# A change to a kernel

A Trainium2 kernel in raw Bass. Each change is traced through the code before it is run; then its result is given, and at the end why.

## The inputs

From the reference program:

~~~python
D_MODEL = 1024
BATCH = 1
SEQ = 1024
DEPTH = 2
DEC_BATCH = 8
DEC_SEQ = 1
PAST_LEN = 4096
PAGE_SIZE = 128
HEAD_DIM = 64
ROT_DIM = HEAD_DIM // 4
ROPE_THETA = 500000.0
DILATED_GROUPS = ((128, 1), (512, 4), (2048, 16))
N_GROUPS_A = len(DILATED_GROUPS)
N_HEADS_A = D_MODEL // HEAD_DIM
N_HEADS_B = D_MODEL // HEAD_DIM
N_KV_HEADS_B = 2
GQA_B = N_HEADS_B // N_KV_HEADS_B
WINDOW_B = 128
BLOCK_B = 128
D_FF = 2816
CONV_W = 3
N_MIXERS = 2
N_LAYERS_A = (DEPTH + 1) // 2
N_LAYERS_B = DEPTH // 2
ALPHA = (2.0 * DEPTH) ** 0.25
BETA = (8.0 * DEPTH) ** -0.25
LN_EPS = 1e-5
NEG_INF = -1e30
SCALE = 1.0 / math.sqrt(HEAD_DIM)
kernel_name = "hybrid_dilated_swa_sink_convffn_step"
~~~

## The kernel

This version passes the check below. Parts that the changes do not touch are left out, as marked.

~~~python
import math
from contextlib import ExitStack
import numpy as np
import concourse.bass as bass
from concourse import mybir
F32 = mybir.dt.float32
F32R = mybir.dt.float32r
ALU = mybir.AluOpType
ACT = mybir.ActivationFunctionType
AX_X = mybir.AxisListType.X
P = 128
D = 1024
SEQ = 1024
# ... lines 14 to 16 left out
HD = 64
# ... lines 18 to 23 left out
NKV_B = 2
GQA_B = NH // NKV_B
# ... lines 26 to 28 left out
SCALE = 1.0 / math.sqrt(HD)
BIG = 1e30
KT = D // P
PAIRS = NH // 2
QT = SEQ // P
FT = DFF // P
CHUNKS = ((0, 352), (352, 352), (704, T - 704))
# ... lines 36 to 38 left out
def f32(ap):
    return ap.bitcast(F32)
def need(eng, sem, count):
    if isinstance(count, int) and count <= 0:
        return
    eng.wait_ge(sem, count)
# ... lines 45 to 61 left out
def product(pe, out, w_hi, w_lo, x_hi, x_lo, first, last):
    pe.matmul(out, w_hi, x_hi, start=first, stop=False)
    pe.matmul(out, w_hi, x_lo, start=False, stop=False)
    return pe.matmul(out, w_lo, x_hi, start=False, stop=last)
# ... lines 66 to 87 left out
        def sb(name, shape, dt=F32):
            return ctx.enter_context(nc.sbuf_tensor("a_" + name, shape, dt))
        def ps(name):
            return ctx.enter_context(nc.psum_tensor("a_" + name, [P, 512], F32))
# ... lines 92 to 94 left out
        w_hi = sb("w_hi", [P, 2, KT, P], F32R)
        w_lo = sb("w_lo", [P, 2, KT, P], F32R)
        kq_hi = sb("kq_hi", [P, 2, 2, SEQ], F32R)
        kq_lo = sb("kq_lo", [P, 2, 2, SEQ], F32R)
        v_hi = sb("v_hi", [P, QT, P], F32R)
        v_lo = sb("v_lo", [P, QT, P], F32R)
        vt = sb("vt", [P, T])
        vraw = sb("vraw", [P, 512])
        cos = sb("cos", [P, T])
        sin = sb("sin", [P, T])
        mask = sb("mask", [P, 2 * P])
        mask3 = sb("mask3", [P, P])
        ident = sb("ident", [P, P])
        ev = sb("ev", [P, 2, CW])
# ... lines 109 to 111 left out
        sp = sb("sp", [P, 2, 2 * P])
        pt_hi = sb("pt_hi", [P, 4 * P], F32R)
        pt_lo = sb("pt_lo", [P, 4 * P], F32R)
# ... lines 115 to 126 left out
        gb = [ps(f"gemm{i}") for i in range(2)]
        s_bank = [ps(f"scores{i}") for i in range(2)]
        pt_bank = ps("probsT")
        pv_bank = ps("pv")
# ... lines 131 to 133 left out
        s_const, s_xin, s_xhi, s_xlo, s_sel = (sem(x) for x in ("const", "xin", "xhi", "xlo", "selr"))
        w_in = [sem("w_in0"), sem("w_in1")]
        s_whi, s_wlo, s_gemm, s_evac = (sem(x) for x in ("whi", "wlo", "gemm", "evac"))
        s_shuf, s_t1, s_t2, s_qp, s_kqhi, s_kqlo = (sem(x) for x in ("shuf", "t1", "t2", "qp", "kqhi", "kqlo"))
        kq_out = [sem("kq_out0"), sem("kq_out1")]
        s_vout, s_vtr, s_vev, s_vhi, s_vlo = (sem(x) for x in ("vout", "vtr", "vev", "vhi", "vlo"))
        s_scores, s_masked, s_probs, s_ptr, s_pthi, s_ptlo, s_pv, s_oev = (
            sem(x) for x in ("scores", "masked", "probs", "ptr", "pthi", "ptlo", "pv", "oev"))
# ... lines 142 to 218 left out
            def body(it, k):
                m = Item(it, k)
                for t in range(9):
                    if m.attends:
                        roll(it, 9 * k + t)
                    if m.attends and t == 0:
                        need(sp_e, s_evac, m.n(9, 9))
                        sp_e.dma_start(dram["vT"][m.g][span(m.p(P), P), :], vt[:, :]).then_inc(s_vout, 16)
                    if m.projects and t in (1, 4, 7):
                        c3 = t // 3 + 3
                        if not (isinstance(it, int) and m.n1(3, c3) >= NB):
                            need(sp_e, s_wlo, m.n1(3, c3 - 1))
                            load_block(m.n1(3, c3), m.parity(3, c3))
                    if m.projects and t - 1 in (0, 1, 2, 5):
                        s = t - 1
                        off, width = CHUNKS[s % 3]
                        need(sp_e, s_qp, m.n1(6, s + 1))
                        if s < 3:
                            sp_e.dma_start(dram["kT"][m.g1][span(m.p1(P), P), off:off + width],
                                           qp[:, s % 2, 0:width]).then_inc(kq_out[s % 2], 16)
                        else:
                            sp_e.dma_start(dram["q_s"][m.g1][span(m.p1(P), P), :],
                                           qp[:, s % 2, width - NS:width]).then_inc(kq_out[s % 2], 16)
                    if m.attends and m.merges and m.g == 0 and t == 2:
                        send_stats(m.p())
                    if m.attends and m.merges and m.g == 2 and t == 0:
                        store_merged(span(m.p(P, -P), P), 1 - m.set, m.p(8))
# ... lines 246 to 568 left out
def trunk(nc, x_hi, x_lo, dram, layer):
# ... lines 570 to 572 left out
    with ctx:
        def sb(name, shape, dt=F32):
            return ctx.enter_context(nc.sbuf_tensor(f"t{layer}_" + name, shape, dt))
# ... lines 576 to 582 left out
        w_hi = sb("w_hi", [P, 2, KT * P], F32R)
        w_lo = sb("w_lo", [P, 2, KT * P], F32R)
# ... lines 585 to 598 left out
        bias = sb("bias", [P, KT])
# ... lines 600 to 602 left out
        s_const, s_oin, s_ohi, s_olo, s_set = (sem(x) for x in ("const", "oin", "ohi", "olo", "set"))
# ... lines 604 to 698 left out
            def split(b, nk):
                act.wait_ge(w_in[b.mod(4)], b.div(4, 1, 16))
                need(act, s_blk, b.val(-1))
                act.copy(w_hi[:, b.mod(2), 0:nk * P], raw[:, b.mod(4), 0:nk * P]).then_inc(s_whi, 1)
# ... lines 703 to 784 left out
            def split(b, nk):
                need(pool, s_whi, b.val(1))
                pool.tensor_tensor(w_lo[:, 1, 0:nk * P], raw[:, b.mod(4), 0:nk * P],
                                   f32(w_hi[:, 1, 0:nk * P]), ALU.subtract).then_inc(s_wlo[1], 1)
# ... lines 789 to 843 left out
        def _(dve):
            def split(b, nk):
                need(dve, s_whi, b.val(1))
                dve.tensor_tensor(w_lo[:, 0, 0:nk * P], raw[:, b.mod(4), 0:nk * P],
                                  f32(w_hi[:, 0, 0:nk * P]), ALU.subtract).then_inc(s_wlo[0], 1)
# ... lines 849 to 873 left out
            def chain(c, m, i, ins):
                steps = 2 if c < NCH - 1 else 3
                ins.then_inc(s_cv, 1)
                need(dve, s_cv, m * steps + (2 * FT * c + i + 1))
            def convolve(c, m, mp):
# ... lines 879 to 885 left out
                if c == NCH - 1:
# ... lines 887 to 891 left out
                    ins = dve.scalar_tensor_tensor(out=s, in0=st(1), scalar=tap(m, 1), in1=s,
# ... lines 893 to 896 left out
                    ins = dve.scalar_tensor_tensor(out=s, in0=gbuf[:, mp, 2 + k:2 + n], scalar=tap(m, 2), in1=s,
# ... lines 898 to 901 left out
                else:
                    chain(c, m, 0, ins)
                    ins = dve.scalar_tensor_tensor(out=a, in0=gbuf[:, mp, 1:1 + k], scalar=tap(m, 1), in1=a,
# ... lines 905 to 933 left out
            def hook(l, i):
# ... lines 935 to 937 left out
                if i == 1:
                    need(dve, s_mean, l + 1)
                    mean = mean_bank[:, 0:n].unsqueeze(1).broadcast_to((P, KT, n))
                    dve.tensor_tensor(zz, zz, mean, ALU.subtract).then_inc(s_zc, 1)
                if i in (2, 3):
# ... lines 943 to 945 left out
                    dve.tensor_reduce(sums2[:, half, 0:n], sq[:, :, 0:n].rearrange("p m t -> p t m"),
                                      op=ALU.add, axis=AX_X).then_inc(s_red, 1)
                if i == 4:
                    need(dve, s_sd, l + 1)
                    dve.reciprocal(rstd[:, 0:n], rstd[:, 0:n]).then_inc(s_rstd, 1)
                    need(dve, s_rstd, l + 1)
                    dve.tensor_tensor(zz, zz, rstd[:, 0:n].unsqueeze(1).broadcast_to((P, KT, n)),
                                      ALU.mult).then_inc(s_norm, 1)
                if i == 7 and not (final and l >= NCH):
                    need(dve, s_y, KT * (l + 1))
                    dve.tensor_tensor(x_lo[:, :, off:off + n], zz, f32(x_hi[:, :, off:off + n]),
                                      ALU.subtract).then_inc(s_ln, 1)
            walk(dve, slot, hook, lambda: residual("d", NCH - 1, KT - 1))
        @block.tensor
        def _(pe):
            def slot(kind, c, m, j, b):
                off, n = CHUNKS[c]
# ... lines 963 to 966 left out
                if kind == "o":
# ... lines 968 to 971 left out
                    xh, xl = ((lambda kt, x=x: x[:, 8 * (c % 2) + kt, 0:n]) for x in (h_hi, h_lo))
                elif kind in "gu":
# ... lines 974 to 981 left out
                    xh, xl = ((lambda kt, x=x: x[:, kt, off:off + n]) for x in (x_hi, x_lo))
                else:
# ... lines 984 to 990 left out
                    xh, xl = ((lambda kt, x=x: x[:, k0 + kt, 0:n]) for x in (h_hi, h_lo))
                for kt in range(nk):
                    cols = slice(kt * P, (kt + 1) * P)
                    last = product(pe, out[:, 0:n], w_hi[:, wp, cols], w_lo[:, wp, cols], xh(kt), xl(kt),
                                   first and kt == 0, last_block and kt == nk - 1)
                last.then_inc(s_blk, 1)
            def hook(l, i):
                n = CHUNKS[l % NCH][1]
# ... lines 999 to 1011 left out
def mixer_b(nc, x_hi, x_lo, dram):
    ctx = ExitStack()
    sems = []
    with ctx:
        def sb(name, shape, dt=F32):
            return ctx.enter_context(nc.sbuf_tensor("b_" + name, shape, dt))
        def ps(name):
            return ctx.enter_context(nc.psum_tensor("b_" + name, [P, 512], F32))
        def sem(name):
            return semaphore(nc, "b_" + name, sems)
        raw = sb("raw", [P, 2, KT * P])
        w_hi = sb("w_hi", [P, 2, KT * P], F32R)
        w_lo = sb("w_lo", [P, 2, KT * P], F32R)
        k_hi = sb("k_hi", [P, NKV_B, SEQ], F32R)
        k_lo = sb("k_lo", [P, NKV_B, SEQ], F32R)
        q_hi = sb("q_hi", [P, 2, SEQ], F32R)
        q_lo = sb("q_lo", [P, 2, SEQ], F32R)
        v_hi = sb("v_hi", [P, NKV_B, QT, 2, HD], F32R)
        v_lo = sb("v_lo", [P, NKV_B, QT, 2, HD], F32R)
        vt = sb("vt", [P, T])
        vraw = sb("vraw", [P, 4, NKV_B, HD])
        cos = sb("cos", [P, T])
        sin = sb("sin", [P, T])
        mask = sb("mask", [P, 2 * P])
        ident = sb("ident", [P, P])
        ev = sb("ev", [P, 2, CW])
# ... lines 1038 to 1058 stand in the diff
        s_whi, s_wlo, s_gemm, s_evac = (sem(x) for x in ("whi", "wlo", "gemm", "evac"))
        s_shuf, s_t1, s_t2, s_qp, s_rhi, s_rlo = (sem(x) for x in ("shuf", "t1", "t2", "qp", "rhi", "rlo"))
        r_out = [sem("r_out0"), sem("r_out1")]
        s_vout, s_vtr, s_vev, s_vhi, s_vlo = (sem(x) for x in ("vout", "vtr", "vev", "vhi", "vlo"))
        (s_scores, s_masked, s_min, s_shift, s_probs, s_es, s_den, s_rden, s_normed, s_ptr, s_pthi, s_ptlo, s_pv,
         s_oev) = (sem(x) for x in ("scores", "masked", "min", "shift", "probs", "es", "den", "rden",
# ... lines 1065 to 1088 stand in the diff
        def _(sp_e):
            def load(b):
                need(sp_e, s_wlo, b - 1)
                sp_e.dma_start(raw[:, b % 2], dram["w_b"][b]).then_inc(w_in[b % 2], 16)
            def store(r):
                off, width = CHUNKS[r % 3]
                need(sp_e, s_qp, r + 1)
                if r < 6:
                    rows = slice(HD * (r // 3), HD * (r // 3) + HD)
                    sp_e.dma_start(dram["kT_b"][rows, off:off + width], qp[0:HD, r % 2, 0:width]
                                   ).then_inc(r_out[r % 2], 16)
                elif r % 3 == 2:
# ... lines 1101 to 1141 stand in the diff
                act.wait_ge(w_in[b % 2], 16 * (b // 2 + 1))
                need(act, s_gemm, 3 * (b - 1))
                act.copy(w_hi[:, b % 2], raw[:, b % 2]).then_inc(s_whi, 1)
            def evacuate(c):
                b, ch = divmod(c, 3)
# ... lines 1147 to 1158 stand in the diff
                n = min(width, SEQ - off)
# ... lines 1160 to 1219 stand in the diff
                need(pool, s_t1, r + 1)
                need(pool, s_t2, r + 1)
# ... lines 1222 to 1250 stand in the diff
            def split(b):
                need(dve, s_whi, b + 1)
                dve.tensor_tensor(w_lo[:, b % 2], raw[:, b % 2], f32(w_hi[:, b % 2]), ALU.subtract).then_inc(s_wlo, 1)
            def rotate(r):
                c = chunk_of(r)
                off, width = CHUNKS[r % 3]
                need(dve, s_evac, c + 1)
                need(dve, s_qp, r)
# ... lines 1259 to 1319 stand in the diff
                b, ch = divmod(c, 3)
# ... lines 1321 to 1387 stand in the diff
    ng = NG if layer == 0 else 1
    kc = KEYS + 1
    with ctx:
        def sb(name, shape, dt=F32):
            return ctx.enter_context(nc.sbuf_tensor(f"d{layer}_" + name, shape, dt))
        def sem(name):
            return semaphore(nc, f"d{layer}_" + name, sems)
        banks = [ctx.enter_context(nc.psum_tensor(f"d{layer}_bank{i}", [P, 512], F32)) for i in range(8)]
        RING = 6
        kp = KT if layer == 0 else 1
        vw = D if layer == 0 else P
        kb = sb("kb", [P, RING, kp, kc])
        vb = sb("vb", [P, RING, vw])
        qbd = sb("qbd", [P, ng, NS, kp, 32])
        qs = sb("qs", [P, ng, PAIRS, NS])
        ks = sb("ks", [P, ng, kp, NS])
        vs = sb("vs", [P, ng, PAIRS if layer == 0 else NKV_B, NS])
        probs = sb("probs", [P, 2, ng * kc])
        nmx = sb("nmx", [P, 2])
        den = sb("den", [P, 2])
        ts = sb("ts", [P, 2])
        es = sb("es", [P, 2])
        sink = sb("sink", [P, 1])
# ... lines 1411 to 1413 left out
        ident = sb("ident", [P, P])
        sel_b = sb("sel_b", [P, 4])
        sel_h = sb("sel_h", [P, P])
        own = sb("own", [P, PAIRS, 4])
        own_x = sb("own_x", [P, 2, PAIRS, 4])
        dn = sb("dn", [P, 2, ng, PAIRS, 4])
        pn = sb("pn", [P, ng, PAIRS, NS])
        om2 = sb("om2", [P, 2, HD])
        ot = sb("ot", [P, PAIRS, NS])
        ot2 = sb("ot2", [P, PAIRS, NS])
# ... lines 1424 to 1427 left out
        s_min, s_new, s_exp, s_es, s_norm, s_tr, s_pts, s_pv, s_om, s_dn, s_fin, s_ot, s_out = (
            sem(x) for x in ("min", "new", "exp", "es", "norm", "tr", "pts", "pv", "om", "dn", "fin", "ot", "out"))
# ... lines 1430 to 1435 left out
        def _(sp):
            if layer == 0:
                for g in range(ng):
                    sp.dma_start(qs[:, g], dram["q_s"][g].rearrange("(m p) s -> p m s", p=P)).then_inc(s_in, 16)
                    sp.dma_start(ks[:, g], dram["kT"][g].rearrange("(m p) s -> p m s", p=P)[:, :, SEQ:T]
                                 ).then_inc(s_in, 16)
                    sp.dma_start(vs[:, g], dram["vT"][g].rearrange("(m p) s -> p m s", p=P)[:, :, SEQ:T]
                                 ).then_inc(s_in, 16)
            else:
                for kv in range(NKV_B):
                    rows = slice(HD * kv, HD * kv + HD)
                    heads = dram["q_sb"][kv * GQA_B * HD:(kv + 1) * GQA_B * HD, :]
                    sp.dma_start(qs[rows, 0], heads.rearrange("(h d) s -> d h s", d=HD)).then_inc(s_in, 16)
                    for x in range(2):
                        sp.dma_start(vs[HD * x:HD * x + HD, 0, kv, :],
                                     dram["vT_b"][rows, SEQ:T]).then_inc(s_in, 16)
                sp.dma_start(ks[:, 0, 0, :], dram["kT_b"][:, SEQ:T]).then_inc(s_in, 16)
                sp.dma_start(sink[:, :], dram["sink_rows"]).then_inc(s_in, 16)
            for dst, name in ((ident[:, :], "ident"), (diag[:, :], f"diag{layer}"), (sel_b[:, :], "sel_b"),
                              (sel_h[:, :], "sel_h"), (own[:, :, :], "own"), (own_x[:, :, :, :], "own_x")):
                sp.dma_start(dst, dram[name]).then_inc(s_in, 16)
            for i, (g, b) in enumerate(units):
                need(sp, s_sc, i - RING + 1)
                sp.dma_start(kb[:, i % RING, :, 0:KEYS], dram[f"k_dec{layer}"][g * NS + b]).then_inc(k_in[i % RING], 16)
            for i, (g, b) in enumerate(vunits):
                need(sp, s_pv, i - RING + 1)
                if layer == 0:
                    src = dram[f"cache{g}"][b, 1].rearrange("(k s) f -> k s f", s=DIL[g])[:, 0, :]
                else:
                    src = dram["cache_b"][b, 1]
                sp.dma_start(vb[:, i % RING, :], src).then_inc(v_in[i % RING], 16)
            sp.wait_ge(s_ot, 1)
            sp.dma_start(dram["o_scr"].rearrange("(m p) s -> p m s", p=P)[:, :, SEQ:T], ot[:, :, :]).then_inc(s_out, 16)
            sp.wait_ge(s_out, 16)
# ... lines 1470 to 1478 left out
        def _(act):
            for half in range(2):
                act.wait_ge(s_min, half + 1)
                lo = 1 if layer else 0
                act.activation(probs[:, half, lo:], banks[half][:, lo:ng * kc], ACT.Exp, scale=-1.0,
                               bias=nmx[:, half:half + 1], accum_out=den[:, half:half + 1]).then_inc(s_exp, 1)
                if layer:
                    act.activation(es[:, half:half + 1], ts[:, half:half + 1], ACT.Exp).then_inc(s_es, 1)
# ... lines 1487 to 1491 left out
        def _(dve):
            dve.wait_ge(s_in, 16 * n_in)
            dve.wait_ge(s_z, 2)
            for g in range(ng):
                for h in range(2):
                    rows = slice(HD * h, HD * h + HD)
                    if layer == 0:
                        dst = qbd[rows, g].rearrange("r b p c -> r b (p c)")[:, :, h:h + 34 * (PAIRS - 1) + 1:34]
                    else:
                        dst = qbd[rows, 0, :, 0, GQA_B * h:GQA_B * h + GQA_B]
# ... lines 1502 to 1504 left out
            def step(ins):
# ... lines 1506 to 1508 left out
            lo = 1 if layer else 0
            for half in range(2):
# ... lines 1511 to 1513 left out
                if layer:
# ... lines 1515 to 1517 left out
                    last = dve.tensor_tensor(ts[:, col], nmx[:, col], sink[:, :], ALU.add)
# ... lines 1519 to 1533 left out
            for half in range(2):
                dve.wait_ge(s_pv, len(vunits) // 2 * (half + 1))
                for i in range(vw // 512 or 1):
                    w = min(512, vw)
                    cols = slice(512 * i, 512 * i + w)
                    src = banks[4 + 2 * half + i][:, 0:w]
                    if layer == 0:
                        last = dve.tensor_tensor(om[:, half, cols], src, diag[:, cols], ALU.mult)
# ... lines 1542 to 1551 left out
            for g in range(ng):
# ... lines 1553 to 1555 left out
                else:
                    half_p = PAIRS // NKV_B
                    for kv in range(NKV_B):
                        sl = slice(kv * half_p, (kv + 1) * half_p)
                        ins = dve.tensor_tensor(ot2[:, sl, :], pn[:, 0, sl, :],
# ... lines 1561 to 1614 left out
    for g, rows in ((2, 8), (1, 1), (0, 1), (3, 1)):
        src, dst = (dram["cache_b"], dram["roll_b"]) if g == 3 else (dram[f"cache{g}"], dram[f"roll{g}"])
# ... lines 1617 to 1651 left out
    cos, sin = np.ones((P, T), f), np.zeros((P, T), f)
# ... lines 1653 to 1660 left out
        cos=cos, sin=sin, ident=np.eye(P, dtype=f),
        mask_a=np.concatenate([np.where(q >= i, f(0), big), cur], 1).astype(f),
        mask_b=np.concatenate([np.where(q > i, f(0), big), cur], 1).astype(f),
# ... lines 1664 to 1668 left out
    row = np.arange(P)
# ... lines 1670 to 1700 left out
    ins["bias_b"] = feature_tiles(np.concatenate([twice(bk, 0), twice(bk, 1), bv, bq]))
# ... lines 1702 to 1726 left out
    dram = {k: nc.dram_tensor(k, v.shape, F32, kind="ExternalInput").ap() for k, v in ins.items()}
# ... lines 1728 to 1747 left out
~~~

## The check

Each version is built for the chip and then run in the instruction-level simulator with its race detector on. The run must end, and the outputs must be finite and agree with the reference within bounds. A version can fail by a data race, a semaphore race, a deadlock, NaN or inf, wrong values, a read of memory that it has not written, or a refusal by the build. The simulator fills memory that was never written with NaN and refuses most reads of bytes that still belong to an earlier tile.

## Change 1, to the kernel above

~~~diff
--- before.py
+++ after.py
@@ -1038,21 +1038,21 @@
         rot = sb("rot", [P, CW])
         t2 = sb("t2", [P, CW])
         qp = sb("qp", [P, 2, CW])
-        sp = sb("sp", [P, 2, 2, 2 * P])
-        pt_hi = sb("pt_hi", [P, 4 * P], F32R)
-        pt_lo = sb("pt_lo", [P, 4 * P], F32R)
+        sp = sb("sp", [P, 3, 2, 2, 2 * P])
+        pt_hi = sb("pt_hi", [P, 2, 2, 4 * P], F32R)
+        pt_lo = sb("pt_lo", [P, 2, 2, 4 * P], F32R)
         o = sb("o", [P, 2, SEQ])
-        nm0 = sb("nm0", [P, 2, 2])
-        nm = sb("nm", [P, 2, 2])
-        ts = sb("ts", [P, 2, 2])
-        es = sb("es", [P, 2, 2])
-        den = sb("den", [P, 2, 2])
-        rden = sb("rden", [P, 2, 2])
+        nm0 = sb("nm0", [P, 3, 2, 2])
+        nm = sb("nm", [P, 3, 2, 2])
+        ts = sb("ts", [P, 3, 2, 2])
+        es = sb("es", [P, 3, 2, 2])
+        den = sb("den", [P, 3, 2, 2])
+        rden = sb("rden", [P, 3, 2, 2])
         nsink = sb("nsink", [P, NH])
         bias = sb("bias", [P, 3 + PAIRS])
-        gb = [ps(f"gemm{i}") for i in range(2)]
+        gemm_bank = ps("gemm")
         s_bank = [[ps(f"scores{i}{h}") for h in range(2)] for i in range(2)]
-        pt_bank = ps("probsT")
+        pt_bank = [ps(f"probsT{i}") for i in range(2)]
         pv_bank = ps("pv")
         s_const, s_prep = sem("const"), sem("prep")
         w_in = [sem("w_in0"), sem("w_in1")]
@@ -1065,24 +1065,33 @@
                                             "normed", "ptr", "pthi", "ptlo", "pv", "oev"))
         o_out = [sem("o_out0"), sem("o_out1")]
         NBLK = 3 + PAIRS
-        NT = PAIRS * QT
+        PER = QT // 2
+        NSTEP = PAIRS * PER
+        LEAD = 12
+        def bank_of(c):
+            return pt_bank[0] if c < LEAD and c % 2 else gemm_bank
+        def bank_free(c):
+            return c - 1 if c < LEAD else c
         def chunk_of(r):
             return r if r < 6 else r + 3
         def stores(r):
             return r < 6 or r % 3 == 2
         def stores_before(r):
             return sum(stores(x) for x in range(r % 2, r, 2))
-        def schedule(start, work, tail):
-            start()
-            for u in range(-1, NT + 1):
-                n, t = divmod(u, QT)
-                nxt = n + 1
-                step = {1: 0, 3: 1, 5: 2}.get(t)
-                mk = step if n >= 0 and nxt < PAIRS and step is not None else None
-                rt = {2: 0, 4: 1, 6: 2}.get(t)
-                rk = rt if n >= 0 and nxt < PAIRS and rt is not None else None
-                work(u, nxt, mk, rk)
-            tail()
+        def first_key(s, i):
+            return P if s % PER == 0 and i == 0 else 0
+        def projected(s):
+            n, j = divmod(s, PER)
+            return LEAD + 3 * n + j if 0 <= s and j < 3 and n + 1 < PAIRS else None
+        def rotated(s):
+            c = projected(s - 1)
+            return None if c is None else c - 3
+        def lowered(s):
+            c = projected(s - 2)
+            return None if c is None else c - 3
+        def steps(body):
+            for s in range(NSTEP + 3):
+                body(s)
         ctx.callback(clear, nc, sems)
         block = ctx.enter_context(nc.Block())
         @block.sync
@@ -1101,41 +1110,39 @@
                     n = r // 3 - 2
                     sp_e.dma_start(dram["q_sb"][n * P:(n + 1) * P, :], qp[:, r % 2, width - NS:width]
                                    ).then_inc(r_out[r % 2], 16)
-            def start():
-                load(0)
-                load(1)
-                for dst, name in ((cos, "cos"), (sin, "sin"), (mask, "mask_b"), (ident, "ident"), (bias, "bias_b")):
-                    sp_e.dma_start(dst[:, :], dram[name]).then_inc(s_const, 16)
-                sp_e.dma_start(nsink[:, :], dram["sinks"].partition_broadcast(P)).then_inc(s_const, 16)
-                load(2)
-                for r in range(3):
-                    store(r)
-                load(3)
-                for r in range(3, 6):
-                    store(r)
-                need(sp_e, s_evac, 9)
-                sp_e.dma_start(dram["vT_b"], vt[:, :]).then_inc(s_vout, 16)
-                load(4)
-                for r in range(6, 9):
-                    store(r)
-            def work(u, nxt, mk, rk):
-                n, t = divmod(u, QT)
-                if t == 0 and nxt + 4 < NBLK:
-                    load(nxt + 4)
-                if rk is not None:
-                    store(6 + 3 * nxt + rk)
-                if t == 2 and n >= 1:
+            def store_o(n):
+                need(sp_e, s_oev, PER * (n + 1))
+                sp_e.dma_start(dram["o_scr"][n * P:(n + 1) * P, 0:SEQ], o[:, n % 2, :]).then_inc(o_out[n % 2], 16)
+            load(0)
+            load(1)
+            for dst, name in ((cos, "cos"), (sin, "sin"), (mask, "mask_b"), (ident, "ident"), (bias, "bias_b")):
+                sp_e.dma_start(dst[:, :], dram[name]).then_inc(s_const, 16)
+            sp_e.dma_start(nsink[:, :], dram["sinks"].partition_broadcast(P)).then_inc(s_const, 16)
+            load(2)
+            for r in range(3):
+                store(r)
+            load(3)
+            for r in range(3, 6):
+                store(r)
+            need(sp_e, s_evac, 9)
+            sp_e.dma_start(dram["vT_b"], vt[:, :]).then_inc(s_vout, 16)
+            load(4)
+            for r in range(6, 9):
+                store(r)
+            def body(s):
+                n, j = divmod(s, PER)
+                if j == 0 and n + 5 < NBLK and s < NSTEP:
+                    load(n + 5)
+                if rotated(s) is not None:
+                    store(rotated(s))
+                if j == 3 and n >= 1:
                     store_o(n - 1)
-            def store_o(n):
-                need(sp_e, s_oev, 8 * (n + 1))
-                sp_e.dma_start(dram["o_scr"][n * P:(n + 1) * P, 0:SEQ], o[:, n % 2, :]).then_inc(o_out[n % 2], 16)
-            def tail():
-                store_o(PAIRS - 1)
-                sp_e.wait_ge(s_vout, 16)
-                for i in range(2):
-                    sp_e.wait_ge(o_out[i], 16 * PAIRS // 2)
-                    sp_e.wait_ge(r_out[i], 16 * sum(stores(x) for x in range(i, 6 + 3 * PAIRS, 2)))
-            schedule(start, work, tail)
+            steps(body)
+            store_o(PAIRS - 1)
+            sp_e.wait_ge(s_vout, 16)
+            for i in range(2):
+                sp_e.wait_ge(o_out[i], 16 * PAIRS // 2)
+                sp_e.wait_ge(r_out[i], 16 * sum(stores(x) for x in range(i, 6 + 3 * PAIRS, 2)))
         @block.scalar
         def _(act):
             def split(b):
@@ -1147,12 +1154,12 @@
                 off, width = CHUNKS[ch]
                 need(act, s_gemm, c + 1)
                 if b == 2:
-                    act.activation(vt[:, off:off + width], gb[c % 2][:, 0:width], ACT.Identity,
+                    act.activation(vt[:, off:off + width], bank_of(c)[:, 0:width], ACT.Identity,
                                    bias=bias[:, 2:3]).then_inc(s_evac, 1)
                     return
                 r = c if b < 2 else c - 3
                 need(act, s_qp, r - 1)
-                act.activation(ev[:, r % 2, 0:width], gb[c % 2][:, 0:width], ACT.Identity, bias=bias[:, b:b + 1],
+                act.activation(ev[:, r % 2, 0:width], bank_of(c)[:, 0:width], ACT.Identity, bias=bias[:, b:b + 1],
                                scale=1.0 if b < 2 else -SCALE).then_inc(s_evac, 1)
             def high(r):
                 off, width = CHUNKS[r % 3]
@@ -1160,60 +1167,70 @@
                 dst = k_hi[:, r // 3, off:off + n] if r < 6 else q_hi[:, r // 3 % 2, off:off + n]
                 need(act, s_qp, r + 1)
                 act.copy(dst, qp[:, r % 2, 0:n]).then_inc(s_rhi, 1)
-            def start():
-                split(0)
-                act.wait_ge(s_prep, 1)
-                for b in range(3):
-                    split(b + 1)
-                    for ch in range(3):
-                        evacuate(3 * b + ch)
-                        if b < 2:
-                            high(3 * b + ch)
-                split(4)
-                for u in range(2):
-                    need(act, s_vtr, u + 1)
-                    need(act, s_vlo, 2 * u)
-                    act.copy(vraw[:, :, :, :].rearrange("p a b c -> p (a b c)"), pv_bank[:, :]).then_inc(s_vev, 1)
+            def high_probs(s):
+                for i in range(2):
+                    c0 = 2 * first_key(s, i)
+                    need(act, s_ptr, 2 * s + i + 1)
+                    need(act, s_pv, 2 * s - 2)
+                    act.copy(pt_hi[:, s % 2, i, c0:], pt_bank[i][:, c0:]).then_inc(s_pthi, 1)
+            def evacuate_o(s):
+                n, j = divmod(s, PER)
+                need(act, s_pv, 2 * s + 2)
+                if j == 0:
+                    need(act, o_out[n % 2], 16 * (n // 2))
+                for h in range(2):
+                    rows = slice(64 * h, 64 * h + 64)
+                    last = act.copy(o[rows, n % 2, 2 * j * P:2 * (j + 1) * P].rearrange("p (i q) -> p i q", i=2),
+                                    pv_bank[rows, :].rearrange("p (i x q) -> p i x q", i=2, x=2)[:, :, h, :])
+                last.then_inc(s_oev, 1)
+            def exponentials(s):
+                need(act, s_min, s + 1)
+                for i in range(2):
+                    w0 = first_key(s, i)
+                    for h in range(2):
+                        act.activation(sp[:, s % 3, i, h, w0:], sp[:, s % 3, i, h, w0:], ACT.Exp,
+                                       bias=nm[:, s % 3, i, h:h + 1], scale=-1.0,
+                                       accum_out=den[:, s % 3, i, h:h + 1]).then_inc(s_probs, 1)
+                need(act, s_shift, s + 1)
+                act.activation(es[:, s % 3], ts[:, s % 3], ACT.Exp).then_inc(s_es, 1)
+            split(0)
+            act.wait_ge(s_prep, 1)
+            for b in range(3):
+                split(b + 1)
                 for ch in range(3):
-                    evacuate(9 + ch)
-                    high(6 + ch)
-            def work(u, nxt, mk, rk):
-                n, t = divmod(u, QT)
-                if 0 <= u < NT:
-                    w0 = (1 - (t > 0)) * P
-                    for h in range(2):
-                        need(act, s_min, u + 1)
-                        act.activation(sp[:, u % 2, h, w0:], sp[:, u % 2, h, w0:], ACT.Exp,
-                                       bias=nm[:, u % 2, h:h + 1], scale=-1.0,
-                                       accum_out=den[:, u % 2, h:h + 1]).then_inc(s_probs, 1)
-                    need(act, s_shift, u + 1)
-                    act.activation(es[:, u % 2, :], ts[:, u % 2, :], ACT.Exp).then_inc(s_es, 1)
-                if rk is not None:
-                    high(6 + 3 * nxt + rk)
-                if mk == 1 and nxt + 4 < NBLK:
-                    split(nxt + 4)
-                if mk is not None:
-                    evacuate(9 + 3 * nxt + mk)
-                if u >= 1:
-                    n1, t1 = divmod(u - 1, QT)
-                    need(act, s_pv, u)
-                    if t1 == 0:
-                        need(act, o_out[n1 % 2], 16 * (n1 // 2))
-                    for h in range(2):
-                        rows = slice(64 * h, 64 * h + 64)
-                        last = act.copy(o[rows, n1 % 2, t1 * P:(t1 + 1) * P], pv_bank[rows, h * P:(h + 1) * P])
-                    last.then_inc(s_oev, 1)
-                if 0 <= u < NT:
-                    c0 = (1 - (t > 0)) * 2 * P
-                    need(act, s_ptr, u + 1)
-                    act.copy(pt_hi[:, c0:], pt_bank[:, c0:]).then_inc(s_pthi, 1)
-            schedule(start, work, lambda: None)
+                    evacuate(3 * b + ch)
+                    if b < 2:
+                        high(3 * b + ch)
+            split(4)
+            evacuate(9)
+            high(6)
+            for u in range(2):
+                need(act, s_vtr, u + 1)
+                need(act, s_vlo, 2 * u)
+                act.copy(vraw[:, :, :, :].rearrange("p a b c -> p (a b c)"), pv_bank[:, :]).then_inc(s_vev, 1)
+            for c in (10, 11):
+                evacuate(c)
+                high(c - 3)
+            def body(s):
+                n, j = divmod(s, PER)
+                if 0 <= s - 2 < NSTEP:
+                    high_probs(s - 2)
+                if 0 <= s - 3:
+                    evacuate_o(s - 3)
+                if lowered(s) is not None:
+                    high(lowered(s))
+                if s < NSTEP:
+                    exponentials(s)
+                    if j == 1 and n + 5 < NBLK:
+                        split(n + 5)
+                if projected(s) is not None:
+                    evacuate(projected(s))
+            steps(body)
         @block.gpsimd
         def _(pool):
             def rotate(r):
                 c = chunk_of(r)
                 off, width = CHUNKS[r % 3]
-                n = min(width, SEQ - off)
                 need(pool, s_evac, c + 1)
                 pool.tensor_tensor(t2[:, 0:width], ev[:, r % 2, 0:width], cos[:, off:off + width],
                                    ALU.mult).then_inc(s_t2, 1)
@@ -1222,29 +1239,45 @@
                 need(pool, s_rhi, r - 1)
                 need(pool, r_out[r % 2], 16 * stores_before(r))
                 pool.tensor_tensor(qp[:, r % 2, 0:width], rot[:, 0:width], t2[:, 0:width], ALU.add).then_inc(s_qp, 1)
+            def low(r):
+                off, width = CHUNKS[r % 3]
+                n = min(width, SEQ - off)
                 need(pool, s_rhi, r + 1)
                 need(pool, s_qp, r + 1)
                 hi, lo = (k_hi[:, r // 3], k_lo[:, r // 3]) if r < 6 else (q_hi[:, r // 3 % 2], q_lo[:, r // 3 % 2])
                 pool.tensor_tensor(lo[:, off:off + n], qp[:, r % 2, 0:n], f32(hi[:, off:off + n]),
                                    ALU.subtract).then_inc(s_rlo, 1)
-            def start():
-                pool.wait_ge(s_const, 16 * 6)
-                for r in range(6):
-                    rotate(r)
-                for u in range(2):
-                    need(pool, s_vev, u + 1)
-                    for kv in range(NKV_B):
-                        src = vraw[:, :, kv, :].unsqueeze(2).broadcast_to((P, 4, 2, HD))
-                        hi, lo = v_hi[:, kv, 4 * u:4 * u + 4], v_lo[:, kv, 4 * u:4 * u + 4]
-                        pool.tensor_copy(hi, src).then_inc(s_vhi, 1)
-                        need(pool, s_vhi, 2 * u + kv + 1)
-                        pool.tensor_tensor(lo, src, f32(hi), ALU.subtract).then_inc(s_vlo, 1)
-                for r in range(6, 9):
-                    rotate(r)
-            def work(u, nxt, mk, rk):
-                if rk is not None:
-                    rotate(6 + 3 * nxt + rk)
-            schedule(start, work, lambda: None)
+            def normalise(s):
+                need(pool, s_rden, s + 1)
+                for i in range(2):
+                    w0 = first_key(s, i)
+                    for h in range(2):
+                        need(pool, s_probs, 4 * s + 2 * i + h + 1)
+                        pool.tensor_scalar(sp[:, s % 3, i, h, w0:], sp[:, s % 3, i, h, w0:],
+                                           rden[:, s % 3, i, h:h + 1], None, ALU.mult).then_inc(s_normed, 1)
+            pool.wait_ge(s_const, 16 * 6)
+            for r in range(7):
+                rotate(r)
+                low(r)
+            for u in range(2):
+                need(pool, s_vev, u + 1)
+                for kv in range(NKV_B):
+                    src = vraw[:, :, kv, :].unsqueeze(2).broadcast_to((P, 4, 2, HD))
+                    hi, lo = v_hi[:, kv, 4 * u:4 * u + 4], v_lo[:, kv, 4 * u:4 * u + 4]
+                    pool.tensor_copy(hi, src).then_inc(s_vhi, 1)
+                    need(pool, s_vhi, 2 * u + kv + 1)
+                    pool.tensor_tensor(lo, src, f32(hi), ALU.subtract).then_inc(s_vlo, 1)
+            for r in (7, 8):
+                rotate(r)
+                low(r)
+            def body(s):
+                if 0 <= s - 1 < NSTEP:
+                    normalise(s - 1)
+                if lowered(s) is not None:
+                    low(lowered(s))
+                if rotated(s) is not None:
+                    rotate(rotated(s))
+            steps(body)
         @block.vector
         def _(dve):
             swap = [i ^ (ROT // 2) if i < ROT else i for i in range(32)]
@@ -1259,61 +1292,59 @@
                 dve.stream_shuffle(rot[:, 0:width], ev[:, r % 2, 0:width], mask=swap).then_inc(s_shuf, 1)
                 need(dve, s_shuf, r + 1)
                 dve.tensor_tensor(rot[:, 0:width], rot[:, 0:width], sin[:, off:off + width], ALU.mult).then_inc(s_t1, 1)
-            def start():
-                dve.wait_ge(s_const, 16 * 6)
-                dve.tensor_scalar(nsink[:, :], nsink[:, :], -1.0, None, ALU.mult)
-                dve.tensor_scalar(bias[:, 3:], bias[:, 3:], -SCALE, None, ALU.mult).then_inc(s_prep, 1)
-                split(0)
-                for b in range(3):
-                    split(b + 1)
-                    for ch in range(3):
-                        if b < 2:
-                            rotate(3 * b + ch)
-                split(4)
-                for r in range(6, 9):
-                    rotate(r)
-            def mask_scores(u):
-                n, t = divmod(u, QT)
-                w0 = (1 - (t > 0)) * P
-                for h in range(2):
-                    need(dve, s_scores, 2 * u + h + 1)
-                    if h == 0:
-                        need(dve, s_ptr, u - 1)
-                    dve.tensor_tensor_reduce(out=sp[:, u % 2, h, w0:], in0=s_bank[u % 2][h][:, w0:2 * P],
-                                             in1=mask[:, w0:], scale=1.0, scalar=3.0e38, op0=ALU.add, op1=ALU.min,
-                                             accum_out=nm0[:, u % 2, h:h + 1]).then_inc(s_masked, 1)
-                need(dve, s_masked, 2 * u + 2)
-                sink = nsink[:, 2 * n:2 * n + 2]
-                dve.tensor_tensor(nm[:, u % 2, :], nm0[:, u % 2, :], sink, ALU.min).then_inc(s_min, 1)
-                need(dve, s_min, u + 1)
-                dve.tensor_tensor(ts[:, u % 2, :], nm[:, u % 2, :], sink, ALU.subtract).then_inc(s_shift, 1)
-            def normalise(u):
-                n, t = divmod(u, QT)
-                w0 = (1 - (t > 0)) * P
-                need(dve, s_probs, 2 * u + 2)
-                need(dve, s_es, u + 1)
-                dve.tensor_tensor(den[:, u % 2, :], den[:, u % 2, :], es[:, u % 2, :], ALU.add).then_inc(s_den, 1)
-                need(dve, s_den, u + 1)
-                dve.reciprocal(rden[:, u % 2, :], den[:, u % 2, :]).then_inc(s_rden, 1)
-                need(dve, s_rden, u + 1)
-                for h in range(2):
-                    dve.tensor_scalar(sp[:, u % 2, h, w0:], sp[:, u % 2, h, w0:], rden[:, u % 2, h:h + 1], None,
-                                      ALU.mult).then_inc(s_normed, 1)
-            def work(u, nxt, mk, rk):
-                if u + 1 < NT:
-                    mask_scores(u + 1)
-                if 0 <= u < NT:
-                    normalise(u)
-                if rk is not None:
-                    rotate(6 + 3 * nxt + rk)
-                if mk == 1 and nxt + 4 < NBLK:
-                    split(nxt + 4)
-                if 0 <= u < NT:
-                    c0 = (1 - (u % QT > 0)) * 2 * P
-                    need(dve, s_pthi, u + 1)
-                    dve.tensor_tensor(pt_lo[:, c0:], pt_bank[:, c0:], f32(pt_hi[:, c0:]), ALU.subtract
-                                      ).then_inc(s_ptlo, 1)
-            schedule(start, work, lambda: None)
+            def mask_scores(s):
+                n, j = divmod(s, PER)
+                need(dve, s_ptr, 2 * (s - 2))
+                for i in range(2):
+                    w0 = first_key(s, i)
+                    for h in range(2):
+                        need(dve, s_scores, 4 * s + 3 + h)
+                        dve.tensor_tensor_reduce(out=sp[:, s % 3, i, h, w0:],
+                                                 in0=s_bank[s % 2][h][:, 2 * P * i + w0:2 * P * (i + 1)],
+                                                 in1=mask[:, w0:], scale=1.0, scalar=3.0e38, op0=ALU.add, op1=ALU.min,
+                                                 accum_out=nm0[:, s % 3, i, h:h + 1]).then_inc(s_masked, 1)
+                need(dve, s_masked, 4 * s + 4)
+                sink = nsink[:, 2 * n:2 * n + 2].unsqueeze(1).broadcast_to((P, 2, 2))
+                dve.tensor_tensor(nm[:, s % 3], nm0[:, s % 3], sink, ALU.min).then_inc(s_min, 1)
+                need(dve, s_min, s + 1)
+                dve.tensor_tensor(ts[:, s % 3], nm[:, s % 3], sink, ALU.subtract).then_inc(s_shift, 1)
+            def invert(s):
+                need(dve, s_probs, 4 * s + 4)
+                need(dve, s_es, s + 1)
+                dve.tensor_tensor(den[:, s % 3], den[:, s % 3], es[:, s % 3], ALU.add).then_inc(s_den, 1)
+                need(dve, s_den, s + 1)
+                dve.reciprocal(rden[:, s % 3], den[:, s % 3]).then_inc(s_rden, 1)
+            def low_probs(s):
+                for i in range(2):
+                    c0 = 2 * first_key(s, i)
+                    need(dve, s_pthi, 2 * s + i + 1)
+                    dve.tensor_tensor(pt_lo[:, s % 2, i, c0:], pt_bank[i][:, c0:], f32(pt_hi[:, s % 2, i, c0:]),
+                                      ALU.subtract).then_inc(s_ptlo, 1)
+            dve.wait_ge(s_const, 16 * 6)
+            dve.tensor_scalar(nsink[:, :], nsink[:, :], -1.0, None, ALU.mult)
+            dve.tensor_scalar(bias[:, 3:], bias[:, 3:], -SCALE, None, ALU.mult).then_inc(s_prep, 1)
+            split(0)
+            for b in range(3):
+                split(b + 1)
+                for ch in range(3):
+                    if b < 2:
+                        rotate(3 * b + ch)
+            split(4)
+            for r in range(6, 9):
+                rotate(r)
+            def body(s):
+                n, j = divmod(s, PER)
+                if s < NSTEP:
+                    mask_scores(s)
+                if 0 <= s - 1 < NSTEP:
+                    invert(s - 1)
+                if 0 <= s - 2 < NSTEP:
+                    low_probs(s - 2)
+                if rotated(s) is not None:
+                    rotate(rotated(s))
+                if s < NSTEP and j == 1 and n + 5 < NBLK:
+                    split(n + 5)
+            steps(body)
         @block.tensor
         def _(pe):
             def chunk(c):
@@ -1321,67 +1352,76 @@
                 off, width = CHUNKS[ch]
                 if ch == 0:
                     need(pe, s_wlo, b + 1)
-                need(pe, s_evac, c - 1)
+                need(pe, s_evac, bank_free(c))
                 for kt in range(KT):
                     cols = slice(kt * P, (kt + 1) * P)
-                    last = product(pe, gb[c % 2][:, 0:width], w_hi[:, b % 2, cols], w_lo[:, b % 2, cols],
+                    last = product(pe, bank_of(c)[:, 0:width], w_hi[:, b % 2, cols], w_lo[:, b % 2, cols],
                                    x_hi[:, kt, off:off + width], x_lo[:, kt, off:off + width], kt == 0, kt == KT - 1)
                 last.then_inc(s_gemm, 1)
-            def start():
-                for c in range(9):
-                    chunk(c)
-                pe.wait_ge(s_const, 16 * 6)
-                for u in range(2):
-                    need(pe, s_evac, 9)
-                    need(pe, s_vev, u)
-                    for i in range(4):
-                        j = 4 * u + i
-                        last = pe.transpose(pv_bank[:, i * P:(i + 1) * P], vt[:, j * P:(j + 1) * P], ident[:, :])
-                    last.then_inc(s_vtr, 1)
-                for c in range(9, 12):
-                    chunk(c)
-            def scores(u):
-                n, t = divmod(u, QT)
-                nb = 1 if t > 0 else 0
-                w0 = (1 - nb) * P
-                if t == 0:
-                    need(pe, s_rlo, 6 + 3 * (n + 1))
-                need(pe, s_masked, 2 * (u - 1))
-                for h in range(2):
-                    rows = slice(64 * h, 64 * h + 64)
-                    qc, kc = slice(t * P, (t + 1) * P), slice((t - nb) * P, (t + 1) * P)
-                    kv = 2 * n // GQA_B
-                    product(pe, s_bank[u % 2][h][:, w0:2 * P], q_hi[rows, n % 2, qc], q_lo[rows, n % 2, qc],
-                            k_hi[rows, kv, kc], k_lo[rows, kv, kc], True, True).then_inc(s_scores, 1)
-            def work(u, nxt, mk, rk):
-                n, t = divmod(u, QT)
-                if u + 1 < NT:
-                    scores(u + 1)
-                if mk is not None:
-                    chunk(9 + 3 * nxt + mk)
-                if u >= 1:
-                    n1, t1 = divmod(u - 1, QT)
-                    need(pe, s_ptlo, u)
-                    need(pe, s_oev, u - 1)
-                    if u == 1:
-                        need(pe, s_vlo, 4)
-                    nb, kv = (1 if t1 > 0 else 0), 2 * n1 // GQA_B
-                    for b in range(1 - nb, 2):
-                        kt = t1 - 1 + b
-                        cols = slice(b * 2 * P, (b + 1) * 2 * P)
-                        last = product(pe, pv_bank[:, 0:2 * P], v_hi[:, kv, kt].rearrange("p x d -> p (x d)"),
-                                       v_lo[:, kv, kt].rearrange("p x d -> p (x d)"),
-                                       pt_hi[:, cols], pt_lo[:, cols], b == 1 - nb, b == 1)
-                    last.then_inc(s_pv, 1)
-                if 0 <= u < NT:
-                    need(pe, s_normed, 2 * u + 2)
-                    need(pe, s_ptlo, u)
-                    for b in range(1 - (t > 0), 2):
+            def scores(s):
+                n, j = divmod(s, PER)
+                kv = 2 * n // GQA_B
+                need(pe, s_rlo, 6 + 3 * n + (1, 2, 3, 3)[j])
+                need(pe, s_masked, 4 * (s - 1))
+                for i in range(2):
+                    t, w0 = 2 * j + i, first_key(s, i)
+                    for h in range(2):
+                        rows = slice(64 * h, 64 * h + 64)
+                        qc, kc = slice(t * P, (t + 1) * P), slice((t - 1) * P + w0, (t + 1) * P)
+                        product(pe, s_bank[s % 2][h][:, 2 * P * i + w0:2 * P * (i + 1)],
+                                q_hi[rows, n % 2, qc], q_lo[rows, n % 2, qc],
+                                k_hi[rows, kv, kc], k_lo[rows, kv, kc], True, True).then_inc(s_scores, 1)
+            def transpose_probs(s):
+                for i in range(2):
+                    need(pe, s_normed, 4 * s + 2 * i + 2)
+                    need(pe, s_ptlo, 2 * (s - 1) + i + 1)
+                    if s == 0:
+                        need(pe, s_evac, LEAD)
+                    for b in range(first_key(s, i) // P, 2):
                         for h in range(2):
                             c = (2 * b + h) * P
-                            last = pe.transpose(pt_bank[:, c:c + P], sp[:, u % 2, h, b * P:(b + 1) * P], ident[:, :])
+                            last = pe.transpose(pt_bank[i][:, c:c + P], sp[:, s % 3, i, h, b * P:(b + 1) * P],
+                                                ident[:, :])
                     last.then_inc(s_ptr, 1)
-            schedule(start, work, lambda: None)
+            def weigh_values(s):
+                n, j = divmod(s, PER)
+                kv = 2 * n // GQA_B
+                need(pe, s_oev, s)
+                if s == 0:
+                    need(pe, s_vlo, 4)
+                for i in range(2):
+                    need(pe, s_ptlo, 2 * s + i + 1)
+                    b0 = first_key(s, i) // P
+                    for b in range(b0, 2):
+                        kt = 2 * j + i - 1 + b
+                        cols = slice(b * 2 * P, (b + 1) * 2 * P)
+                        last = product(pe, pv_bank[:, 2 * P * i:2 * P * (i + 1)],
+                                       v_hi[:, kv, kt].rearrange("p x d -> p (x d)"),
+                                       v_lo[:, kv, kt].rearrange("p x d -> p (x d)"),
+                                       pt_hi[:, s % 2, i, cols], pt_lo[:, s % 2, i, cols], b == b0, b == 1)
+                    last.then_inc(s_pv, 1)
+            for c in range(10):
+                chunk(c)
+            pe.wait_ge(s_const, 16 * 6)
+            for u in range(2):
+                need(pe, s_evac, 9)
+                need(pe, s_vev, u)
+                for i in range(4):
+                    j = 4 * u + i
+                    last = pe.transpose(pv_bank[:, i * P:(i + 1) * P], vt[:, j * P:(j + 1) * P], ident[:, :])
+                last.then_inc(s_vtr, 1)
+            for c in (10, 11):
+                chunk(c)
+            def body(s):
+                if s < NSTEP:
+                    scores(s)
+                if 0 <= s - 2 < NSTEP:
+                    transpose_probs(s - 2)
+                if 0 <= s - 3:
+                    weigh_values(s - 3)
+                if projected(s) is not None:
+                    chunk(projected(s))
+            steps(body)
 def decode(nc, dram, layer):
     ctx = ExitStack()
     sems = []
~~~

### Trace

1. The hunks in order.
- Buffers: `sp` becomes [P,3,2,2,256], `pt_hi`/`pt_lo` [P,2,2,512], and the six statistics gain a leading 3. `gb` (2 banks) becomes `gemm_bank`; `pt_bank` becomes two banks.
- Helpers: `bank_of`, `bank_free`, `first_key`, `projected`, `rotated`, `lowered` and `steps` replace `schedule`; NSTEP = 32, PER = 4.
- Sync: loads, stores and `store_o` are re-timed.
- Scalar: `high_probs`, `evacuate_o` and `exponentials` work per pair of tiles.
- Pool: `low` is split from `rotate`; `normalise` moves here.
- Vector: `mask_scores`, `invert`, `low_probs`.
- Tensor: `scores` and `weigh_values` over half-bank outputs, `transpose_probs` into one bank per tile.

2. Space. PSUM: 1 + 4 + 2 + 1 = 8 banks, the old count. SBUF growth per partition: `sp` goes from 4096 to 12288 bytes, `pt_hi` and `pt_lo` from 2048 to 8192 each, so about +20 KiB. Named sizes: raw, w_hi, w_lo 8 KiB each (24); k_hi, k_lo, q_hi, q_lo 8 KiB each (32); v_hi, v_lo 2·8·128·4 = 8 KiB each (16); vt, cos, sin about 4 KiB each (12.1); vraw 2; mask 1, ident 0.5; ev 2·352·4 = 2.8, rot and t2 1.4 each, qp 2.8; sp 12, pt 16, o 8. This is about 132 KiB. x_hi and x_lo, held outside, are 8·1032·4 = 33 KiB each, so 198.5 KiB. The limit is about 208 KiB, and other outside allocations are not printed. The margin is near 9 KiB, so no refusal follows.

3. Projection bank order. `bank_of(c)`: for c < 12, odd c uses pt_bank[0], even uses gemm_bank; c ≥ 12 uses gemm_bank. `need(pe, s_evac, bank_free(c))`: c = 11 waits for 10 evacuations, so chunk 9, the previous user of pt_bank[0], is out. c = 12 waits for 12, so chunk 10 is out; c = 13 waits for 13, so chunk 12 is out. The waits for c < 12 equal the old c − 1. pt_bank[0] passes to transposes behind `need(pe, s_evac, LEAD)` = 12. Closed.

4. Prologue order. Tensor does chunks 0–9, then the v transposes, then 10 and 11. Chunk 9 needs s_wlo 4, which needs `split(3)` on Scalar and Vector. Scalar runs split(b+1) before evacuating block b; split(3) needs s_gemm 3·2 = 6 and load(3) on w_in[1]. `load(3)` needs s_wlo 2 and follows store(0..2). These stand as before. `split(4)` on Scalar needs s_gemm 9; it then runs evacuate(9), high(6), the two vraw copies, then 10 and 11. evacuate(9): r = 6, needs s_qp 5. high(6) needs s_qp 7, so Pool's rotate(6), which needs s_t1 7 from Vector. Vector's rotate(6) follows its split(4), which needs s_whi 5, already issued by Scalar. Pool runs `range(7)`, so rotate(6) and low(6) precede the vraw work. No cycle.
Does Vector's split(4) overwrite w_lo[0] early? s_whi 5 implies s_gemm 9, so block 2 is finished. The load of block 4 into raw[0] waits for s_wlo 3. Closed.

5. Later chunks. projected(s): n = 0, j = 0,1,2 gives c = 12,13,14; n = 6 gives 30,31,32; n = 7 gives None. NBLK = 11, so blocks 3..10 and chunks to 32. rotated(s) at j = 1,2,3 gives r = 9,10,11; lowered at j = 2,3 and the next j = 0 gives the same r. At s = 4, lowered is projected(2) − 3 = 11. Loads: at j = 0, load(n+5), block 5 at n = 0, needs s_wlo 4. Splits at j = 1: block 5, Scalar needs s_gemm 12, which is chunk 11, met; w_hi[1] held block 3. For n = 1, split(6) needs s_gemm 15 = chunks through 14. w_hi[0] held block 4 = chunks 12–14. Closed. Chunk 15 at s = 4 needs s_wlo 6, given at s = 1.

6. q buffers. scores(s) waits `6 + 3*n + (1, 2, 3, 3)[j]` of s_rlo. n = 0, j = 0 needs 7: r = 6 covers columns 0–351 and tiles 0, 1 reach 255. j = 1 needs 8: tiles 2, 3 reach 511, below 704. j = 2 needs 9: all. s_rlo comes from Pool after s_rhi r+1, so the hi halves exist. k needs r 0..5. n = 1 at s = 4: s_rlo 10, low(9) at s = 2; j = 1 (s = 5) needs 11, low(10) at s = 3; j = 2 (s = 6) needs 12, low(11) at s = 4. Each producer is at an earlier step.
Question: does high(r) for n+1 overwrite q_hi[(n+1)%2] while scores of n − 1 read it? r = 12 belongs to pair 2 and writes q_hi[0], read by pair 0 at steps 0..3. high(12) runs at s = 6; Scalar's chain is s_qp 13 from rotate(12), from s_evac 16, s_gemm 16, and chunk 15 is issued on Tensor at s = 4 after scores(3). Matmuls complete in program order. Closed.

7. ev/qp/rot reuse. evacuate writes ev[r%2] after `need(act, s_qp, r - 1)`, so r − 2's Pool sum is in, which implies its t1 and t2 are done. Vector's rotate waits s_qp r, freeing `rot`. Pool's rotate writes t2 with `need(pool, s_evac, c+1)` only; the previous reader of t2 is its own rotate(r−1) addition. Before, Pool waited `need(pool, s_qp, r + 1)` in the low half right after; low(r−1) is now after rotate(r−1) or after the next step. In body, `lowered(s)` precedes `rotated(s)`; at s = 2 low(9) then rotate(10). low(r−1) waits s_qp r. So t2 is free. qp[r%2] overwritten by rotate(r): last readers are high(r−2), covered by s_rhi r−1, and low(r−2), on Pool: low(r−1), which follows it, waits only s_rhi and s_qp. Does it observe low(r−2)'s completion? The same lag existed before, when low(r−2) preceded rotate(r−1) and rotate(r) with no s_rlo wait, and that version passes. Stores are covered by r_out with stores_before(r).

8. Scores banks. scores(s) writes s_bank[s%2][h], two column halves, each with start and stop. The first product of i = 1 clears bits of the whole bank, but group i = 0 is already complete, so its data stays. `need(pe, s_masked, 4 * (s - 1))` covers step s−2, the last user of that bank pair. Reader: `need(dve, s_scores, 4 * s + 3 + h)`. The increments per step run (i0,h0), (i0,h1), (i1,h0), (i1,h1) = 4s+1..4s+4. For h = 0 the wait is 4s+3, so bank h = 0 has both halves written before Vector touches it; for h = 1 it is 4s+4. No bank conflict; for i = 1, h = 0 the data is also in. The first tile of a pair has w0 = 128: columns 128–255; the slice starts (t−1)·128+128 = 0. Good.

9. sp slot. mask_scores(s) writes sp[s%3] after `need(dve, s_ptr, 2 * (s - 2))`: step s−3's transposes are 2(s−3)+2 = 2s−4. Exact. nm0, nm, ts, es, den slots: nm[s%3] last read by exp(s−3), implied by s_ptr through s_normed and s_probs. ts by es(s−3): s_es is waited in invert(s−3), earlier on Vector. den written by exp(s), last accessed by reciprocal(s−3): s_rden reaches Pool, s_normed, s_ptr, s_min, Scalar. rden read by Pool normalise(s−3): invert(s) follows s_probs(s), behind s_ptr. Closed.

10. exponentials: s_min s+1 waited; the sp masks are implied through s_masked 4s+4. In-place Exp with accumulator for full w0 range. `es` uses 3-D slice [P,2,2], contiguous. Sink broadcast: nsink [P,2] → [P,1,2] → (P,2,2): step 0 over i. Legal free-dim step. Values: nm = min(nm0, −sink), ts = nm − (−sink) = nm + sink; exp(ts) matches the sign of scores negated by −SCALE. Unchanged mathematics.

11. normalise on Pool: operands all SBUF, scalar rden [P,1] per partition; Pool never touches PSUM. `need(pool, s_rden, s + 1)` and s_probs 4s+2i+h+1. Transposes wait s_normed 4s+2i+2. tensor_scalar multiply with a pointer is the same form Vector used; the Trainium skill does not limit it on this engine.

12. pt banks. transpose_probs(s) writes pt_bank[i] after `need(pe, s_ptlo, 2 * (s - 1) + i + 1)`: low_probs(s−1, i), which itself waited s_pthi for that copy, so both readers are done. high_probs waits s_ptr 2s+i+1, low_probs s_pthi 2s+i+1, so Scalar and Vector never share a bank. pt_hi[s%2] overwrite: `need(act, s_pv, 2 * s - 2)` = step s−2's two products. pt_lo[s%2] has only s_pthi, which implies that wait. Closed.

13. pv bank. weigh_values(s) waits s_oev s, meaning evacuate_o(s−1) incremented on the second copy. The first copy (rows 0–63) carries no increment: Scalar is strict FIFO and the previous code used the same `last`; order across the two is in issue. Group i = 1's start clears bits after group 0 finished. For s = 0, pv_bank follows the vraw copies: s_vlo 4 covers them. evacuate_o waits s_pv 2s+2, so no Tensor write overlaps. Its layout: bank columns split (i, x, q) = 2·2·128, taking x = h on rows 64h; destination columns 256j..256j+255 as (i,q). This equals the earlier `h * P` columns per tile. o slot: wait o_out at j = 0; n = 2 waits 16 for o_out[0]. store_o waits s_oev 4(n+1).

14. Cross-engine deadlock at steady state, step s. Tensor: scores(s) needs masked(s−2); transposes(s−2) need normed(s−2), which Pool does at its step s−1, and ptlo(s−3), Vector's step s−1; weigh(s−3) needs ptlo(s−3) and oev(s−4), Scalar's step s−1; the chunk needs evac c, Scalar's step s−1. Vector: mask(s) needs scores(s), ptr(s−3); invert(s−1) needs exp(s−1); low_probs(s−2) needs pthi, Scalar's step s beginning. Scalar at s: high_probs(s−2) needs Tensor's transposes(s); evacuate_o(s−3) needs weigh(s); high(lowered) needs Pool's rotate at s−1; exp(s) needs mask(s); evacuate needs chunk(s) and s_qp r−1. For r = 10 at s = 1 (evacuate c = 13) s_qp 9 is from the prologue; at s = 2, r = 11 needs s_qp 10, rotate(9) at Pool's step 1. Pool at s: normalise(s−1) needs invert(s−1) on Vector's step s; low needs high at s; rotate needs Vector's rotate at s, and s_rhi r−1 earlier. Vector's rotate(r) needs s_qp r from Pool's step s−1. Vector's split at j = 1 needs Scalar's split after exp(s). Acyclic.
Sync: at j = 0, load(n+5) needs s_wlo n+4, given earlier; store_o(n−1) at j = 3, s = 4n+3, needs evacuate_o(4n−1) at Scalar's step 4n+2. For n = 8, s = 32..34, j = 0..2, so nothing is stored; store_o(7) follows the loop. store_o(6) is at s = 31. Scalar's evacuate_o(4n, j = 0) waits pair n−2's store, earlier. Closed.

15. Partial-wait races on semaphores: s_normed, s_probs, s_ptr each rise on one engine only. Pool's normalise increments reach the wait in order. r_out and o_out alternate by slot with the previous store awaited. `store_o` for n = 0 and n = 2 share o_out[0], the second behind the wait of evacuate_o. Load raw[b%2] waits s_wlo b−1, which implies the copy read.

16. Weighing. Every reordered buffer meets a matching wait. The riskiest new access is Vector reading half of a score bank while Tensor fills the other half; `need(dve, s_scores, 4 * s + 3 + h)` closes it. The remaining doubt is unseen SBUF outside this function and Pool's qp or t2 reuse under the race detector. The forecast is a pass.

Verdict before the run: it passes the check (chance of passing: 80 in 100).

### Result

The version passed the check. It also gave the right result on a Trainium2 chip.

## Why change 1 passed

A near version failed with a data race:

~~~text
PsumBankConflict: PSUM bank conflict (core 0): DVE READ(b_scores00) and the earlier PE WRITE(b_scores00) both use PSUM bank 1, partitions 0-31, and nothing orders them: the earlier instruction is PE instruction #13983 and engine DVE is only synchronized with PE instructions through #13977.
Prior Instruction I-25542 :  PE Matmult out=[dt.float32@b_scores00_set+256:[[512, 128], [1, 256]]] in=[dt.float32r@b_k_hi_set:[[2048, 64], [1, 256]], dt.float32r@b_q_lo_set+128:[[2048, 64], [1, 128]]] start_tensor_calc=False stop_tensor_calc=True tile_size=(64, 128) tile_position=(0, 0)  update:S[b_scores]++1
[cut]
~~~

From that version to this one:

~~~diff
--- before.py
+++ after.py
@@ -1299,5 +1299,5 @@
                     w0 = first_key(s, i)
                     for h in range(2):
-                        need(dve, s_scores, 4 * s + 2 * i + h + 1)
+                        need(dve, s_scores, 4 * s + 3 + h)
                         dve.tensor_tensor_reduce(out=sp[:, s % 3, i, h, w0:],
                                                  in0=s_bank[s % 2][h][:, 2 * P * i + w0:2 * P * (i + 1)],
~~~

The easiest place to break is the score bank. `scores(s)` now puts two query tiles into one bank, and writes in the order (i0,h0), (i0,h1), (i1,h0), (i1,h1), raising `s_scores` to 4s+1 through 4s+4. Bank `s_bank[s % 2][0]` is therefore finished only at 4s+3, and the h = 1 bank at 4s+4. `need(dve, s_scores, 4 * s + 3 + h)` waits for exactly that.

The near version waited for `4 * s + 2 * i + h + 1`. For i = 0, h = 0 that is 4s+1, so DVE could read the first tile's columns while PE was still to write columns 256 to 511 of the same bank. The message names that pair: a DVE read of b_scores00 and a PE write at b_scores00+256 with q_lo+128, the second tile of h = 0. PE is known through #13977 and the write is #13983. The six instructions from #13978 to #13983 fit two three-matmul products, (i0,h1) and (i1,h0), and the write named is the last of them.

The deciding rule is the PSUM page's, and the message applies it: two engines on one bank and quadrant must be ordered, even at disjoint columns. Reuse two steps later is held by `need(pe, s_masked, 4 * (s - 1))`. The result states that this version also came out right on the chip; no chip run of the near version is shown.

The trace in hindsight. Step 8 decided it: it recounted `4 * s + 3 + h` against the four increments and saw that each bank has both halves before DVE reads. Step 16 named the same access as the riskiest, and the near version's message confirms that risk.

One false number is in step 2, "33 KiB each": its own product, 8·1032·4 = 33,024 bytes, is 32.25 KiB, so its total falls to about 197 KiB. That step also guessed, since the values of `T` and `CW` and the outside allocations are not printed; the successful build settles the space doubt. The doubt in step 16 about Pool's reuse of `qp` and `t2` is settled for the simulator's race detector by the pass.

To carry over. When a change packs two tiles into one PSUM bank and quadrant, and PE does not wait for the reader between them, count the semaphore to the last matmul that writes anywhere in that bank and quadrant, not to the tile being read, before another engine touches it.
